# Rotary embedding of keys and queries: pair swap moved from TensorE matmuls to VectorE shuffles, with PE waits and sine table adapted

A Trainium2 kernel in raw Bass, reviewed for correctness before it was run.

## The reference

~~~python
import jax, jax.numpy as jnp
from jax import lax
import numpy as np
D_MODEL = 1024
BATCH = 1
SEQ = 128
DEPTH = 1
DEC_BATCH = 1
DEC_SEQ = 1024
PAST_LEN = 128
GRID_W = 64
HEAD_DIM = 64
ATTN_WIDTH = D_MODEL // 2
N_HEADS = ATTN_WIDTH // HEAD_DIM
N_KV_HEADS = max(N_HEADS // 4, 1)
Q_PER_KV = N_HEADS // N_KV_HEADS
KV_WIDTH = N_KV_HEADS * HEAD_DIM
CONV_WIDTH = D_MODEL - ATTN_WIDTH
CONV_K = 3
WINDOW = 128
BLOCK = 128
ROPE_BASE = 10000.0
AXIS_DIM = HEAD_DIM // 2
N_FREQ = AXIS_DIM // 2
N_GROUPS = 4
EXPERTS_PER_GROUP = 8
N_EXPERTS = N_GROUPS * EXPERTS_PER_GROUP
TOP_K = 2
D_EXPERT = D_MODEL // 4
IN_WIDTH = ATTN_WIDTH + 2 * KV_WIDTH + 3 * CONV_WIDTH
EPS = 1e-6
NEG = -1e30
SCALE = HEAD_DIM ** -0.5
kernel_name = "hybrid_swa_shortconv_hmoe_diffusion_step"
def rmsnorm(x, g):
    xf = x.astype(jnp.float32)
    y = xf * lax.rsqrt(jnp.mean(xf * xf, axis=-1, keepdims=True) + EPS)
    return (y * g.astype(jnp.float32)).astype(x.dtype)
def adaln(cvec, w_mod, b_mod):
    m = jax.nn.silu(cvec) @ w_mod + b_mod
    return jnp.split(m[:, None, :], 6, axis=-1)
def project(h, w_in):
    b, n, _ = h.shape
    cuts = np.cumsum([ATTN_WIDTH, KV_WIDTH, KV_WIDTH, CONV_WIDTH, CONV_WIDTH]).tolist()
    q, k, v, bg, cg, xin = jnp.split(h @ w_in, cuts, axis=-1)
    q = q.reshape(b, n, N_HEADS, HEAD_DIM)
    k = k.reshape(b, n, N_KV_HEADS, HEAD_DIM)
    v = v.reshape(b, n, N_KV_HEADS, HEAD_DIM)
    return q, k, v, bg, cg, xin
def short_conv_mixer(bg, cg, xin, conv_w, conv_b):
    u = cg * xin
    n = u.shape[1]
    pad = CONV_K // 2
    up = jnp.pad(u, ((0, 0), (pad, pad), (0, 0)))
    y = sum(up[:, j:j + n] * conv_w[j] for j in range(CONV_K)) + conv_b
    return bg * y
def _rot(x, ang):
    cos = jnp.cos(ang)[None, :, None, :].astype(x.dtype)
    sin = jnp.sin(ang)[None, :, None, :].astype(x.dtype)
    x1, x2 = x[..., :N_FREQ], x[..., N_FREQ:]
    return jnp.concatenate([x1 * cos - x2 * sin, x1 * sin + x2 * cos], axis=-1)
def axial_rope(x):
    n = x.shape[1]
    t = jnp.arange(n)
    inv = ROPE_BASE ** (-jnp.arange(N_FREQ, dtype=jnp.float32) / N_FREQ)
    rows = (t // GRID_W).astype(jnp.float32)
    cols = (t % GRID_W).astype(jnp.float32)
    return jnp.concatenate([_rot(x[..., :AXIS_DIM], rows[:, None] * inv),
                            _rot(x[..., AXIS_DIM:], cols[:, None] * inv)], axis=-1)
def _sink_col(sink, shape):
    sk = sink.astype(jnp.float32).reshape(N_KV_HEADS, Q_PER_KV, 1, 1)
    return jnp.broadcast_to(sk, shape[:-1] + (1,))
def context_attention(q, k, v, sink):
    b, s = q.shape[:2]
    nb = s // BLOCK
    qb = q.reshape(b, nb, BLOCK, N_KV_HEADS, Q_PER_KV, HEAD_DIM).transpose(1, 0, 2, 3, 4, 5)
    def one_block(qblk):
        sc = jnp.einsum('bqkgd,bskd->bkgqs', qblk, k, preferred_element_type=jnp.float32) * SCALE
        sc = jnp.concatenate([sc, _sink_col(sink, sc.shape)], axis=-1)
        p = jax.nn.softmax(sc, axis=-1)[..., :-1].astype(v.dtype)
        return jnp.einsum('bkgqs,bskd->bqkgd', p, v)
    o = lax.map(one_block, qb)
    return o.transpose(1, 0, 2, 3, 4, 5).reshape(b, s, ATTN_WIDTH)
def latent_attention(q, k, v, ck, cv, sink):
    b, n = q.shape[:2]
    nb = n // BLOCK
    qb = q.reshape(b, nb, BLOCK, N_KV_HEADS, Q_PER_KV, HEAD_DIM)
    def band(a):
        ap = jnp.pad(a, ((0, 0), (BLOCK, BLOCK), (0, 0), (0, 0)))
        ap = ap.reshape(b, nb + 2, BLOCK, N_KV_HEADS, HEAD_DIM)
        return jnp.concatenate([ap[:, :-2], ap[:, 1:-1], ap[:, 2:]], axis=2)
    kb, vb = band(k), band(v)
    blk = jnp.arange(nb)[:, None]
    qpos = blk * BLOCK + jnp.arange(BLOCK)[None, :]
    kpos = (blk - 1) * BLOCK + jnp.arange(3 * BLOCK)[None, :]
    mask = ((jnp.abs(qpos[:, :, None] - kpos[:, None, :]) <= WINDOW)
            & (kpos[:, None, :] >= 0) & (kpos[:, None, :] < n))
    s_loc = jnp.einsum('bnqkgd,bnskd->bnkgqs', qb, kb, preferred_element_type=jnp.float32) * SCALE
    s_loc = jnp.where(mask[None, :, None, None], s_loc, NEG)
    s_ctx = jnp.einsum('bnqkgd,bpkd->bnkgqp', qb, ck, preferred_element_type=jnp.float32) * SCALE
    sc = jnp.concatenate([s_loc, s_ctx, _sink_col(sink, s_loc.shape)], axis=-1)
    p = jax.nn.softmax(sc, axis=-1)
    n_loc = 3 * BLOCK
    n_ctx = ck.shape[1]
    p_loc = p[..., :n_loc].astype(v.dtype)
    p_ctx = p[..., n_loc:n_loc + n_ctx].astype(v.dtype)
    o = (jnp.einsum('bnkgqs,bnskd->bnqkgd', p_loc, vb)
         + jnp.einsum('bnkgqp,bpkd->bnqkgd', p_ctx, cv))
    return o.reshape(b, n, ATTN_WIDTH)
def hier_moe(h, w_coarse, b_coarse, w_fine, b_fine, w_gate, w_up, w_down):
    b, n, d = h.shape
    t = h.reshape(b * n, d)
    pg_all = jax.nn.softmax((t @ w_coarse + b_coarse).astype(jnp.float32), axis=-1)
    grp = jnp.argmax(pg_all, axis=-1)
    pg = jnp.max(pg_all, axis=-1)
    fine = (t @ w_fine + b_fine).astype(jnp.float32).reshape(-1, N_GROUPS, EXPERTS_PER_GROUP)
    fine = jnp.take_along_axis(fine, grp[:, None, None], axis=1)[:, 0]
    top_v, top_i = lax.top_k(fine, TOP_K)
    pe = jax.nn.softmax(top_v, axis=-1) * pg[:, None]
    eidx = grp[:, None] * EXPERTS_PER_GROUP + top_i
    gates = jnp.sum(jax.nn.one_hot(eidx, N_EXPERTS, dtype=jnp.float32) * pe[..., None], axis=1).astype(t.dtype)
    a = (jax.nn.silu(jnp.einsum('td,edf->tef', t, w_gate))
         * jnp.einsum('td,edf->tef', t, w_up) * gates[:, :, None])
    y = jnp.einsum('tef,efd->td', a, w_down)
    return y.reshape(b, n, d)
def trunk_layer(x, cvec, ctx_kv, w_mod, b_mod, norm1_g, w_in, conv_w, conv_b, sink,
                attn_out_g, conv_out_g, w_o, norm2_g, w_coarse, b_coarse, w_fine, b_fine,
                w_gate, w_up, w_down):
    sh1, sc1, g1, sh2, sc2, g2 = adaln(cvec, w_mod, b_mod)
    h = rmsnorm(x, norm1_g) * (1 + sc1) + sh1
    q, k, v, bg, cg, xin = project(h, w_in)
    if ctx_kv is None:
        attn = context_attention(q, k, v, sink)
    else:
        attn = latent_attention(axial_rope(q), axial_rope(k), v, ctx_kv[0], ctx_kv[1], sink)
    conv = short_conv_mixer(bg, cg, xin, conv_w, conv_b)
    mixed = jnp.concatenate([rmsnorm(attn, attn_out_g), rmsnorm(conv, conv_out_g)], axis=-1) @ w_o
    x = x + g1 * mixed
    h2 = rmsnorm(x, norm2_g) * (1 + sc2) + sh2
    x = x + g2 * hier_moe(h2, w_coarse, b_coarse, w_fine, b_fine, w_gate, w_up, w_down)
    return x, k, v
def setup_inputs(seed: int = 0) -> dict:
    key = jax.random.key(seed)
    ks = jax.random.split(key, 32)
    f32 = jnp.float32
    def nrm(k, shape, scale):
        return jax.random.normal(k, shape, f32) * scale
    L, D = DEPTH, D_MODEL
    return {
        "x_prompt": nrm(ks[0], (BATCH, SEQ, D), 1.0),
        "x_sample": nrm(ks[1], (DEC_BATCH, DEC_SEQ, D), 1.0),
        "cache_k": nrm(ks[2], (DEC_BATCH, DEPTH, PAST_LEN, N_KV_HEADS, HEAD_DIM), 1.0),
        "cache_v": nrm(ks[3], (DEC_BATCH, DEPTH, PAST_LEN, N_KV_HEADS, HEAD_DIM), 1.0),
        "c": nrm(ks[4], (DEC_BATCH, D), 1.0),
        "c_ctx": nrm(ks[5], (D,), 1.0),
        "w_mod": nrm(ks[6], (L, D, 6 * D), 0.5 * D ** -0.5),
        "b_mod": nrm(ks[7], (L, 6 * D), 0.02),
        "norm1_g": 1.0 + nrm(ks[8], (L, D), 0.02),
        "w_in": nrm(ks[9], (L, D, IN_WIDTH), D ** -0.5),
        "conv_w": nrm(ks[10], (L, CONV_K, CONV_WIDTH), CONV_K ** -0.5),
        "conv_b": nrm(ks[11], (L, CONV_WIDTH), 0.02),
        "sink": nrm(ks[12], (L, N_HEADS), 0.5),
        "attn_out_g": 1.0 + nrm(ks[13], (L, ATTN_WIDTH), 0.02),
        "conv_out_g": 1.0 + nrm(ks[14], (L, CONV_WIDTH), 0.02),
        "w_o": nrm(ks[15], (L, ATTN_WIDTH + CONV_WIDTH, D), (ATTN_WIDTH + CONV_WIDTH) ** -0.5),
        "norm2_g": 1.0 + nrm(ks[16], (L, D), 0.02),
        "w_coarse": nrm(ks[17], (L, D, N_GROUPS), D ** -0.5),
        "b_coarse": nrm(ks[18], (L, N_GROUPS), 0.01),
        "w_fine": nrm(ks[19], (L, D, N_EXPERTS), D ** -0.5),
        "b_fine": nrm(ks[20], (L, N_EXPERTS), 0.01),
        "w_gate": nrm(ks[21], (L, N_EXPERTS, D, D_EXPERT), D ** -0.5),
        "w_up": nrm(ks[22], (L, N_EXPERTS, D, D_EXPERT), D ** -0.5),
        "w_down": nrm(ks[23], (L, N_EXPERTS, D_EXPERT, D), D_EXPERT ** -0.5),
        "final_g": 1.0 + nrm(ks[24], (D,), 0.02),
    }
def reference(x_prompt, x_sample, cache_k, cache_v, c, c_ctx, w_mod, b_mod, norm1_g, w_in,
              conv_w, conv_b, sink, attn_out_g, conv_out_g, w_o, norm2_g, w_coarse, b_coarse,
              w_fine, b_fine, w_gate, w_up, w_down, final_g):
    yp = x_prompt
    new_ks, new_vs = [], []
    for l in range(DEPTH):
        yp, k_l, v_l = trunk_layer(
            yp, c_ctx[None], None, w_mod[l], b_mod[l], norm1_g[l], w_in[l], conv_w[l], conv_b[l],
            sink[l], attn_out_g[l], conv_out_g[l], w_o[l], norm2_g[l], w_coarse[l], b_coarse[l],
            w_fine[l], b_fine[l], w_gate[l], w_up[l], w_down[l])
        new_ks.append(k_l)
        new_vs.append(v_l)
    y_prompt = rmsnorm(yp, final_g)
    new_k = jnp.stack(new_ks, axis=1)
    new_v = jnp.stack(new_vs, axis=1)
    ys = x_sample
    for l in range(DEPTH):
        ys, _, _ = trunk_layer(
            ys, c, (cache_k[:, l], cache_v[:, l]), w_mod[l], b_mod[l], norm1_g[l], w_in[l],
            conv_w[l], conv_b[l], sink[l], attn_out_g[l], conv_out_g[l], w_o[l], norm2_g[l],
            w_coarse[l], b_coarse[l], w_fine[l], b_fine[l], w_gate[l], w_up[l], w_down[l])
    y_sample = rmsnorm(ys, final_g)
    return (y_prompt, y_sample, new_k, new_v)
_drawn_inputs = setup_inputs
def setup_inputs(seed=0):
    import zlib
    import numpy as np
    out = dict(_drawn_inputs(seed))
    spreads = {}
    factors = {'norm1_g': 3.063,
     'conv_b': 8.0,
     'sink': 64.0,
     'attn_out_g': 8.0,
     'conv_out_g': 5.815,
     'norm2_g': 3.738,
     'b_coarse': 6.193,
     'b_fine': 8.0,
     'final_g': 8.106,
     'cache_k': 8.0,
     'cache_v': 8.0}
    for name, (base, spread) in spreads.items():
        noise = np.random.default_rng([zlib.crc32(name.encode()), seed]).standard_normal(out[name].shape)
        drawn = base * np.exp(spread * noise) if base else spread * noise
        out[name] = __import__('jax').numpy.asarray(drawn.astype(out[name].dtype))
    for name, factor in factors.items():
        out[name] = (out[name] * factor).astype(out[name].dtype)
    return out
~~~

## The kernel before

This version passed the check below.

Parts that the change does not touch are left out, as marked.

~~~python
import concourse.bass as bass
from concourse import mybir
from contextlib import ExitStack
import numpy as np
P = 128
D = 1024
KD = D // P
N_LAT, N_CTX = 1024, 128
T = N_LAT + N_CTX
NT = T // P
NB = N_LAT // P
HD = 64
KV = 2
QG = 4
H = KV * QG
CG = 4
GROUPS, PER_GROUP = 4, 8
NE = GROUPS * PER_GROUP
TOPK = 2
FE = 256
NROUTE = GROUPS + NE
IN_CHUNKS = 3 * CG + QG + 2
MODS = 12
TG = 3
TGN = T // TG
EPS = 1e-6
NEG = -1e30
SCALE = HD ** -0.5
BIG = 1 << 20
ROUNDS = T // P
def build(nc, a):
    F32, F32R = mybir.dt.float32, mybir.dt.float32r
    I32, U32 = mybir.dt.int32, mybir.dt.uint32
    ACT, ALU = mybir.ActivationFunctionType, mybir.AluOpType
    AX = mybir.AxisListType.X
    ds = bass.ds
    root = ExitStack()
    def allocator(stack, side="left"):
        def sb(name, shape, dt=F32):
            return stack.enter_context(nc.sbuf_tensor(name, shape, dt, side=side))
        return sb
    def sem(name):
        return root.enter_context(nc.semaphore(name))
# ... lines 44 to 56 left out
    h2_rows = nc.dram_tensor("h2_rows", (T, D), F32, kind="Internal").ap()
    y_rows = nc.dram_tensor("y_rows", (T * TOPK, D), F32, kind="Internal").ap()
    mod_parts = nc.dram_tensor("mod_parts", (2, 4 * D), F32, kind="Internal").ap()
    mod_rows = nc.dram_tensor("mod_rows", (2, 3 * D), F32, kind="Internal").ap()
    mod_g2 = nc.dram_tensor("mod_g2", (1, 2 * D), F32, kind="Internal").ap()
    with root:
        sb = allocator(root)
        PS = root.enter_context(nc.psum_tensor("PS", [P, 8, 512], F32))
# ... lines 65 to 74 left out
        eps_col = sb("eps_col", [P, 1])
        chain = Chain(None, "s_chain")
        s_const = sem("s_const")
        s_ident = sem("s_ident")
# ... lines 79 to 82 left out
        HALF, FC = KD // 2 * 2 * FE, FE // P
# ... lines 84 to 92 left out
        with ExitStack() as same:
# ... lines 94 to 103 left out
            sb3("inv_row_room", [P, QG * P])
            sb3("below_band", [P, 2120 + 2 * N_LAT + 2 * P])
            band = sb3("band", [P, 7 * P])
            neg_sink = sb3("neg_sink", [P, H])
# ... lines 108 to 160 left out
        s_gemv2 = sem("s_gemv2")
        s_modp2 = sem("s_modp2")
        s_tap = sem("s_tap")
        s_y0 = sem("s_y0")
        s_ctx = sem("s_ctx")
        s_table = sem("s_table")
        s_raw = sem("s_raw")
        s_rot = sem("s_rot")
        s_rope = sem("s_rope")
        s_turned = sem("s_turned")
        s_nat = sem("s_nat")
        s_kvout = sem("s_kvout")
        s_sink = sem("s_sink")
# ... lines 174 to 189 left out
        with ExitStack() as same:
            modA = allocator(same, "right")("modA", [P, 2 * D])
        kT = sb23("kT", [P, T])
        v_nat = sb23("v_nat", [P, NT, P])
        ckT = sb23("ckT", [P, P])
        cv = sb23("cv", [P, P])
        qT = cat[:, 0:QG, :]
        with ExitStack() as st:
            sb2 = allocator(st)
# ... lines 199 to 201 left out
            with ExitStack() as same:
                sb1 = allocator(same)
                xn = [sb1(f"xn{i}", [P, D]) for i in range(2)]
                sqj = sb1("sqj", [P, D])
            work = [sb2(f"work{i}", [P, T]) for i in range(3)]
            rope_rot = sb2("rope_rot", [P, P])
            selcol = sb2("selcol", [P, 2])
# ... lines 209 to 225 left out
            NEXTRA = MODS - 4
            tables = sb2("tables", [P, 2 * N_LAT + 2 * P])
            cosT, sinT = tables[:, 0:N_LAT], tables[:, N_LAT:2 * N_LAT]
            xin_sb, u_sb, y_sb = work
            ck_raw = tables[:, 2 * N_LAT:2 * N_LAT + P]
            nat = tables[:, 2 * N_LAT + P:2 * N_LAT + 2 * P]
            sums_of = [modA[:].rearrange("p (j n) -> p j n", j=4),
                       mods[:, 2 * D:].rearrange("p (j n) -> p j n", j=4)]
            PAIRS = NEXTRA // 2
            PAIR_AT = [4, 7, 10, 15]
            HALVES_AT = {n: [(m, 0), (m, 1)] for m, n in enumerate([3, 4, 6, 7, 9, 10, 12])}
            HALVES_AT |= {13: [(7, 0)], 14: [(7, 1)]}
            EARLY = 6
            HEAD = EARLY * P
            XPART = [0, 0, 1, 1, 2, 2, 3, 3, 3]
            TAILS = [(0, slice(HEAD, N_LAT)), (1, slice(N_LAT, T))]
            NCONV = 3 * CG
            V_PARTS = [4, 4, 1]
            def banks(s):
                return PS[:, 3 * s:3 * s + 3, 0:TGN]
            def shift_of(s):
                return PS[:, 3 * s + 2, TGN:TGN + 2]
            def pieces(s, *aps):
                b = 3 * s + 2
                yield (1, PS[:, b, N_LAT - HEAD:TGN], *(ap[:, N_LAT:T] for ap in aps))
                yield (0, PS[:, b, 0:N_LAT - HEAD], *(ap[:, HEAD:N_LAT] for ap in aps))
                yield (0, PS[:, b - 2:b, 0:TGN], *(ap[:, 0:HEAD].rearrange(
                    "p (g n) -> p g n", g=2) for ap in aps))
            NBLK = NT
            NSTEP = NBLK * QG
            def key_blocks(b):
                return [b] if b == NB else [t for t in range(b - 1, b + 2) if 0 <= t < NB]
            def chunks_of(b):
                return 1 if b == NB else 1 + len(key_blocks(b))
            def mask_of(b):
                first = 0 if 0 < b < NB else 4 * P
                return band[:, first:first + chunks_of(b) * P]
            def att_sync(sp):
                def first_slice(s):
                    if s >= 2:
                        sp.wait_ge(s_gemv, s - 1)
                    sp.dma_start(wms[s % 2][:], a["w_mod"][s]).then_inc(s_wm[s % 2], 16)
                def chunk(n):
                    if n >= 2:
                        sp.wait_ge(s_wlo, n - 1)
                    sp.dma_start(w_raw[n % 2][:].rearrange("p k n -> p (k n)"), a["w_in"][n]
                                 ).then_inc(s_wi[n % 2], 16)
# ... lines 273 to 312 left out
                for n in range(4, IN_CHUNKS):
# ... lines 314 to 317 left out
                    if n == 8:
                        sp.dma_start(cosT, a["cos"]).then_inc(s_table, 16)
                        sp.dma_start(sinT, a["sin"]).then_inc(s_table, 16)
                        sp.dma_start(ck_raw, a["cache_k"]).then_inc(s_table, 16)
                sp.wait_ge(s_nat, 5)
                sp.dma_start(a["new_k"], nat[:, 0:P]).then_inc(s_kvout, 16)
                sp.dma_start(a["new_v"], v_nat[:, NB, :]).then_inc(s_kvout, 16)
# ... lines 325 to 334 left out
            def att_gpsimd(pool):
# ... lines 336 to 340 left out
                pool.memset(mods[:, 0:2 * D], 0.0).then_inc(s_modclear, 1)
                pool.wait_ge(s_modp2, PAIRS)
                for b in range(2):
                    for c in range(2):
# ... lines 345 to 396 left out
            def att_scalar(act):
# ... lines 398 to 415 left out
                def keep(t):
                    act.wait_ge(s_xT, t + 1)
                    for dst, src in turned_rows(t):
                        last = act.activation(dst, src, ACT.Copy)
                    last.then_inc(s_kept, 1)
                def h_head(k):
# ... lines 422 to 465 left out
                def evict(s, out):
# ... lines 467 to 469 left out
                    act.wait_ge(s_abias, taken_a[0])
                    for c, src, dst in pieces(s, out):
                        last = act.activation(dst, src, ACT.Identity, bias=bias_a[:, b, c:c + 1])
                    return last
                def take_xin(g):
# ... lines 475 to 492 left out
                for n in range(NCONV, IN_CHUNKS + 1):
# ... lines 494 to 497 left out
                    if n > NCONV:
# ... lines 499 to 501 left out
                        elif n == 14:
                            act.wait_ge(s_rope, 1)
                            act.wait_ge(s_turned, 1)
                        elif n == 15:
                            act.wait_ge(s_turned, 4)
                        else:
                            act.wait_ge(s_rope, n - 14)
                        evict((n - 1) % 2, work[0][:]).then_inc(s_raw, 1)
                def weigh(m, v):
                    b, slot, q = m // QG, 2 * (m % QG) + v, 2 * m + v
# ... lines 512 to 518 left out
                def take(m):
                    b, j, n = m // QG, m % QG, chunks_of(m // QG)
                    act.wait_ge(s_pT, 2 * m + 1)
                    if m == QG:
                        act.wait_ge(s_rope, 6)
                        act.wait_ge(s_kvout, 32)
                    if b >= 2:
# ... lines 526 to 532 left out
                for s in range(NSTEP + 2):
                    if s >= 2:
                        take(s - 2)
                    if s < NSTEP:
                        weigh(s, 0)
                        weigh(s, 1)
                    if s % QG == (1 if s < QG else 0) and s // QG < KD:
                        wo_high(s // QG)
                    if s == NSTEP - QG:
# ... lines 542 to 548 left out
            def att_vector(dve):
# ... lines 550 to 553 left out
                def norm(t):
# ... lines 555 to 558 left out
                    if t >= 2:
                        dve.wait_ge(s_xT, t - 1)
                    dve.tensor_scalar(xn[b][:], xs[:, t, :], ssq[b][:, 0:1], None,
                                      ALU.mult).then_inc(s_xn, 1)
                def low(n):
# ... lines 564 to 566 left out
                def keep(t):
                    dve.wait_ge(s_xT, t + 1)
                    for dst, src in turned_rows(t):
                        last = dve.tensor_copy(dst, src)
                    last.then_inc(s_keptd, 1)
                def mod_row(s, bank):
# ... lines 573 to 651 left out
                def keep_pair(p):
                    dve.wait_ge(s_gemv2, p + 1)
                    dst = mods[:, p * 512:p * 512 + 512]
                    dve.tensor_tensor(dst, PS[:, 6, :], dst, ALU.add).then_inc(s_modp2, 1)
                added = [0]
                def add_rows(m, h):
                    dve.wait_ge(s_wmh[h], 16 * (m + 1))
                    for k in range(4 * h, 4 * h + 4):
                        for c in range(2):
                            o = sums_of[m // 2 % 2][:, 2 * (m % 2) + c, :]
                            by = c_pad[:, k, c:c + 1]
                            if k == 0:
                                dve.tensor_scalar(o, wm[:, 0, :], by, None, ALU.mult
                                                  ).then_inc(s_acc, 1)
                            else:
# ... lines 667 to 671 left out
                def gated(s, out, other):
# ... lines 673 to 675 left out
                    dve.wait_ge(s_dbias, taken_d[0])
                    for c, src, by, dst in pieces(s, other, out):
                        last = dve.scalar_tensor_tensor(dst, src, bias_d[:, b, c:c + 1], by,
                                                        ALU.add, ALU.mult)
                    last.then_inc(s_taken, 1)
                dve.wait_ge(s_mod_bias2, 32)
                for n in range(2, NCONV):
# ... lines 683 to 687 left out
                    for m, h in HALVES_AT.get(n, []):
                        add_rows(m, h)
                        if n % 3 == 0 and h == 0:
                            low(n + 1)
                    if n % 3 == 2:
                        dve.wait_ge(s_xin, g + 1)
                        dve.wait_ge(s_proj, n)
                        gated((n - 1) % 2, u_sb[:], xin_sb[:])
                        dve.wait_ge(s_y0, g + 1)
                        w0, w2 = conv_w[:, 3 * g:3 * g + 1], conv_w[:, 3 * g + 2:3 * g + 3]
                        for m, (lo, hi, off, w) in enumerate([
                                (1, N_LAT, -1, w0), (N_LAT + 1, T, -1, w0),
                                (0, N_LAT - 1, 1, w2), (N_LAT, T - 1, 1, w2)]):
                            if m:
                                dve.wait_ge(s_tap, 4 * g + m)
                            dve.scalar_tensor_tensor(
                                y_sb[:, lo:hi], u_sb[:, lo + off:hi + off], w,
                                y_sb[:, lo:hi], ALU.mult, ALU.add).then_inc(s_tap, 1)
                        low(n + 1)
                        dve.wait_ge(s_tap, 4 * g + 4)
                        dve.wait_ge(s_proj, n + 1)
                        gated(n % 2, cat[:, QG + g, :], y_sb[:])
                turn = chain
                chain.eng = dve
                def rope(i, c, dst):
                    dve.wait_ge(s_raw, c + 1)
                    turn.link(dve.tensor_tensor(work[1][:, 0:N_LAT], work[0][:, 0:N_LAT],
                                                cosT, ALU.mult))
                    dve.wait_ge(s_rot, i + 1)
                    turn.link(dve.tensor_tensor(
                        work[2][:, 0:N_LAT].rearrange("p (a n) -> p a n", a=2),
                        PS[:, 6:8, :], sinT.rearrange("p (a n) -> p a n", a=2), ALU.mult))
                    turn.link(dve.tensor_copy(dst[:, N_LAT:T], work[0][:, N_LAT:T]))
                    dve.tensor_tensor(dst[:, 0:N_LAT], work[1][:, 0:N_LAT],
                                      work[2][:, 0:N_LAT], ALU.add).then_inc(s_rope, 1)
                def rope_half(h):
                    cols = slice(h * 512, h * 512 + 512)
                    dst = qT[:, 3, :]
                    dve.wait_ge(s_raw, 6)
                    turn.link(dve.tensor_tensor(work[1][:, cols], work[0][:, cols], cosT[:, cols],
                                                ALU.mult))
                    dve.wait_ge(s_rot, 5)
                    turn.link(dve.tensor_tensor(work[2][:, cols], PS[:, 6 + h, :], sinT[:, cols],
                                                ALU.mult))
                    if h:
                        turn.link(dve.tensor_copy(dst[:, N_LAT:T], work[0][:, N_LAT:T]))
                    dve.tensor_tensor(dst[:, cols], work[1][:, cols], work[2][:, cols], ALU.add
                                      ).then_inc(s_rope, 1)
                def turned_values(part):
                    dve.wait_ge(s_turned, part + 2)
                    first, nb = 4 * part, V_PARTS[part]
                    src = PS[:, 7 - part % 2, 0:nb * P].rearrange("p (b n) -> p b n", n=P)
                    dve.tensor_copy(v_nat[:, first:first + nb, :], src).then_inc(s_nat, 1)
                low(13)
                keep_pair(2)
                add_rows(6, 0)
                add_rows(6, 1)
                low(14)
                add_rows(7, 0)
                dve.wait_ge(s_table, 48)
                rope(0, 0, kT)
                dve.wait_ge(s_turned, 1)
                dve.tensor_copy(nat[:, 0:P], PS[:, 6, 0:P]).then_inc(s_nat, 1)
                dve.tensor_copy(ckT[:], PS[:, 6, P:2 * P]).then_inc(s_nat, 1)
                low(15)
                add_rows(7, 1)
                turned_values(0)
                turned_values(1)
                low(16)
                turned_values(2)
                rope(1, 2, qT[:, 0, :])
                low(17)
                keep_pair(3)
                rope(2, 3, qT[:, 1, :])
                dve.wait_ge(s_modrows, 64)
                dve.wait_ge(s_sink, 32)
                dve.tensor_scalar(neg_sink[:], neg_sink[:], -1.0, None, ALU.mult
                                  ).then_inc(s_sinkcol, 1)
                dve.wait_ge(s_sinkcol, 1)
                dve.tensor_copy(scores[:, :, 0:1], neg_sink[:].unsqueeze(2)
                                ).then_inc(s_sinkcol, 1)
                dve.wait_ge(s_sinkcol, 2)
                rope(3, 4, qT[:, 2, :])
                def negate(m, v):
                    b, slot, q = m // QG, 2 * (m % QG) + v, 2 * m + v
                    wide = chunks_of(b) * P
                    dve.wait_ge(s_score, 2 * m + 2)
                    if b:
                        dve.wait_ge(s_exp, q - H + 1)
                    dve.tensor_tensor_reduce(
                        out=scores[:, slot, 1:wide + 1], in0=PS[:, 2 * (m % 2) + v, 0:wide],
                        in1=mask_of(b), scale=-SCALE, scalar=neg_sink[:, slot:slot + 1],
                        op0=ALU.add, op1=ALU.min,
                        accum_out=neg_max[:, slot:slot + 1]).then_inc(s_masked, 1)
                def take(m):
                    b, j, n = m // QG, m % QG, chunks_of(m // QG)
                    dve.wait_ge(s_pT, 2 * m + 2)
                    if m == QG:
                        dve.wait_ge(s_kvout, 32)
                    if b >= 2:
                        dve.wait_ge(s_pv, b - 1)
# ... lines 789 to 800 left out
                for s in range(NSTEP + 6):
# ... lines 802 to 810 left out
                    if s == NSTEP - 3:
                        dve.wait_ge(s_chi, 1)
                        dve.tensor_tensor(cat_lo[0][:], tile(cat, 0), raw(cat_hi[0][:]),
                                          ALU.subtract).then_inc(s_clo, 1)
                    if s % QG == 1 and s > 2 * QG:
                        out(s // QG - 2)
            def att_tensor(pe):
                def turn(t):
                    pe.wait_ge(s_xn, t + 1)
                    if EARLY > t >= 2:
# ... lines 821 to 843 left out
                def products(n, k, gs):
                    b = n % 2
                    for g in gs:
# ... lines 847 to 852 left out
                        last = pe.matmul(o, w_lo[b][:, k, :], h_hi[:, k, tok],
                                         start=False, stop=k == KD - 1)
                    if k == KD - 1 and g == TG - 1:
                        last.then_inc(s_proj, 1)
                def project(n):
# ... lines 858 to 860 left out
                def pair_sum(p):
                    pe.wait_ge(s_acc, 32 * (p + 1))
                    if p:
                        pe.wait_ge(s_modp2, p)
                    for j in range(4):
                        last = pe.matmul(PS[32 * j:32 * j + 32, 6, :], ones[:, 0:32],
# ... lines 867 to 869 left out
                for t in range(EARLY):
                    turn(t)
                pe.wait_ge(s_cpad, 1)
                mod_sum(0, 4)
# ... lines 874 to 879 left out
                for k in range(KD):
# ... lines 881 to 889 left out
                    if k == 3:
                        turn(6)
                    if k == 4:
                        turn(7)
                    if k == 6:
                        turn(8)
                        pe.wait_ge(s_s1, 4)
                        mod_sum(2, 6)
# ... lines 898 to 902 left out
                for n in range(2):
                    for k in range(KD):
                        if n == 0:
                            pe.wait_ge(s_hlb, 2 * k + 2)
                            if k % 4 == 0:
                                pe.wait_ge(s_shiftlo, k // 4 + 1)
                        products(n, k, [TG - 1])
                for n in range(2, NCONV):
                    g = n // 3
                    if n % 3 == 0:
                        pe.wait_ge(s_taken, 2 * g - 1)
                    if n % 3 == 1:
                        pe.wait_ge(s_taken, 2 * g)
                    if n % 3 == 2:
                        pe.wait_ge(s_xin, g + 1)
                    project(n)
                    if n in PAIR_AT:
                        pair_sum(PAIR_AT.index(n))
                def rotate(i, c):
                    pe.wait_ge(s_raw, c + 1)
                    pe.wait_ge(s_rope, i)
                    if i == 1:
                        pe.wait_ge(s_nat, 5)
                    for half in range(2):
                        last = pe.matmul(PS[:, 6 + half, :], rope_rot[:],
                                         work[0][:, half * 512:half * 512 + 512],
                                         start=True, stop=True)
                    last.then_inc(s_rot, 1)
                def turn_keys():
                    pe.wait_ge(s_rope, 1)
                    pe.transpose(PS[:, 6, 0:P], work[0][:, N_LAT:T], ident[:])
                    pe.transpose(PS[:, 6, P:2 * P], ck_raw, ident[:]).then_inc(s_turned, 1)
                def turn_values(part):
                    if part == 0:
                        pe.wait_ge(s_raw, 2)
                    else:
                        pe.wait_ge(s_nat, part + 1)
                    for m in range(V_PARTS[part]):
                        t = 4 * part + m
                        last = pe.transpose(PS[:, 7 - part % 2, m * P:(m + 1) * P],
                                            work[0][:, t * P:(t + 1) * P], ident[:])
                    last.then_inc(s_turned, 1)
                pe.wait_ge(s_ctx, 32)
                for n in range(NCONV, IN_CHUNKS):
                    if n < 14:
                        pe.wait_ge(s_taken, n - 5)
                    else:
                        pe.wait_ge(s_raw, n - 13)
                    pe.wait_ge(s_wlo, n + 1)
                    for k in range(KD):
                        products(n, k, range(TG))
                        if n == 13 and k == 4:
                            pe.wait_ge(s_table, 48)
                            pe.wait_ge(s_modp2, 3)
                            rotate(0, 0)
                        if n == 14 and k == 1:
                            turn_keys()
                        if n == 14 and k == 5:
                            turn_values(0)
                            turn_values(1)
                        if n == 15 and k == 1:
                            turn_values(2)
                        if n == 16 and k == 1:
                            pe.wait_ge(s_rope, 2)
                            pair_sum(3)
                        if n == 16 and k == 5:
                            pe.wait_ge(s_modp2, 4)
                        if n >= 15 and k == 5:
                            rotate(n - 14, n - 13)
                def score(m):
                    b, g = m // QG, m % QG
                    if m >= 2:
                        pe.wait_ge(s_masked, 2 * m - 2)
                    if m == 1:
                        pe.wait_ge(s_raw, 6)
                    if m in (3, QG + 3):
                        pe.wait_ge(s_rope, 5 + m // QG)
                    kb = key_blocks(b)
                    own = kb[0] * P, (kb[-1] + 1) * P
                    parts = [(0, kT, own)] if b == NB else [(0, ckT, (0, P)), (P, kT, own)]
                    for o, keys, (lo, hi) in parts:
                        for v in range(KV):
                            r = slice(HD * v, HD * v + HD)
                            last = pe.matmul(PS[:, 2 * (m % 2) + v, o:o + hi - lo],
                                             cat[r, g, b * P:(b + 1) * P], keys[r, lo:hi],
                                             start=True, stop=True)
                            if o == parts[-1][0]:
                                last.then_inc(s_score, 1)
                def turn(m, v):
                    q = 2 * m + v
                    pe.wait_ge(s_norm, q + 1)
# ... lines 994 to 1000 left out
                def values(b, c):
                    n = chunks_of(b)
                    if c == 0:
                        for v in range(KV):
                            pe.wait_ge(s_pTs[v], QG * (b + 1))
                        if b >= 2:
                            pe.wait_ge(s_o, b - 1)
                    for v in range(KV):
                        r = slice(HD * v, HD * v + HD)
                        if b < NB and c == 0:
                            w = cv[:, r]
                        else:
                            w = v_nat[:, key_blocks(b)[c - 1 if b < NB else 0], r]
                        last = pe.matmul(PS[r, 6 + b % 2, :], w, pT[b % 2][:, c, v, :, :],
                                         start=c == 0, stop=c == n - 1)
                    if c == n - 1:
                        last.then_inc(s_pv, 1)
                for s in range(NSTEP + 6):
                    if s < NSTEP:
                        score(s)
                    if s == 1:
                        rotate(4, 5)
                    if 2 <= s < NSTEP + 2:
                        turn(s - 2, 0)
                        turn(s - 2, 1)
                    if s >= 6:
                        b, c = (s - 6) // QG, (s - 6) % QG
                        if c < chunks_of(b):
                            values(b, c)
                    if s == NSTEP + 2:
                        square_sums(pe, 0)
                    if NSTEP - 1 <= s < NSTEP + 3:
                        main_group(pe, 0, (s + 1 - NSTEP) // 2, (s + 1 - NSTEP) % 2)
        stack12.close()
        stack34 = ExitStack()
        sb34 = allocator(stack34)
        sb34("wo_hi_held", [P, KD, D], F32R)
        sb34("wo_lo_held", [P, KD, D], F32R)
        stack23.close()
        s_p4 = sem("s_p4")
# ... lines 1041 to 1097 left out
        with ExitStack() as st:
# ... lines 1099 to 1136 left out
            TABLE, WITHIN, TOTALS = 2 * NE, 4 * NE, 7 * NE
            LAST = NT - 1
            PLACED = 4
            GROUP_TILES = [(0, 2), (2, 2), (4, 2), (6, 3)]
            PLACE_AT = [0, 2, 0, 2]
            ATT_BANKS, CONV_BANKS = PS[:, 0:2, :], PS[:, 2:4, :]
            HALF_COLS = [slice(0, 512), slice(512, 1024)]
            HALF_CHUNKS = [slice(0, KD // 2), slice(KD // 2, KD)]
# ... lines 1145 to 1149 left out
            def mix_sync(sp):
# ... lines 1151 to 1163 left out
                def spread_rows(c):
                    sp.dma_start(rows[:, c, :, :].rearrange("p v n -> p (v n)"),
                                 mod_rows[c:c + 1, 0:3 * D].to_broadcast([P, 3 * D])
                                 ).then_inc(s_rows[c], 16)
                sp.wait_ge(s_rope, 6)
                sp.wait_ge(s_modrows, 64)
                spread_rows(0)
# ... lines 1171 to 1195 left out
            def mix_gpsimd(pool):
# ... lines 1197 to 1215 left out
                for n in range(3):
                    pool.indirect_dma_start(
                        out=xrows[:, n, :], out_offset=None, in_=h2_rows,
                        in_offset=bass.IndirectOffsetOnAxis(tabg[:, n:n + 1].bitcast(U32), 0),
                        bounds_check=T - 1, oob_is_err=False).then_inc(s_gx[n], 16)
# ... lines 1221 to 1554 left out
            def mix_tensor(pe):
# ... lines 1556 to 1563 left out
                def turn_chunks(t, ks):
# ... lines 1565 to 1567 left out
                    last.then_inc(s_h2T, 1)
                def turn(t):
                    pe.wait_ge(s_h2, t + 1)
                    if t:
# ... lines 1572 to 1695 left out
        LAP = (NE + 2) // 3
        HELD = NE - 1
        ORDER = [4, 5, 0, 1, 8, 6, 2, 3, 7]
        DVE_SUM = ORDER[1]
        POOL_SUMS = ORDER[2:7]
        with ExitStack() as st:
# ... lines 1702 to 1741 left out
            with nc.Block() as block:
# ... lines 1743 to 1939 left out
                def _(dve):
# ... lines 1941 to 1979 left out
                    def read_table(done):
# ... lines 1981 to 1989 left out
                        dve.tensor_copy(gtab[:], PS[:, 7, NE:2 * NE]).then_inc(s_tab, 1)
                        dve.tensor_scalar(of_ctx[:], PS[:, 7, 0:NE], float(TOPK * N_LAT), None,
                                          ALU.is_gt).then_inc(s_tab, 1)
                    dve.wait_ge(s_fronthi, fronthi_base + 1)
# ... lines 1994 to 2033 left out
                    def one_round(r):
                        dve.wait_ge(s_odone, NE * r + 1)
                        dve.tensor_scalar(slotf[:], slotf[:], float(P), None, ALU.subtract
                                          ).then_inc(s_shift, 1)
                        dve.wait_ge(s_shift, r + 1)
# ... lines 2039 to 2093 left out
                def _(pe):
# ... lines 2095 to 2097 left out
                    def turn_x(n):
# ... lines 2099 to 2102 left out
                        for k in range(KD):
                            last = pe.transpose(PS[:, 3 + k // 4, (k % 4) * P:(k % 4 + 1) * P],
                                                cols[:, k, :], ident[:])
                            if n == 0 and k == 3:
                                last.then_inc(s_front, 1)
                        last.then_inc(s_turnx, 1)
# ... lines 2109 to 2117 left out
                    def gate_up(n, h):
                        pe.wait_ge(s_lo, 2 * n + h + 1)
                        if n == 0 and h == 0:
                            pe.wait_ge(s_frontlo, frontlo_base + 1)
                        elif h == 0 or n == 0:
# ... lines 2123 to 2147 left out
                    def table():
                        for k in range(TOPK):
                            for t in range(NT):
                                last = pe.matmul(
                                    PS[:, 7, 0:2 * NE], match[:, k, t, :],
                                    entry[:, k, t, :, :].rearrange("p a e -> p (a e)"),
                                    start=k == 0 and t == 0, stop=k == TOPK - 1 and t == NT - 1)
                        last.then_inc(s_tabps, 1)
                    turn_x(0)
# ... lines 2157 to 2208 left out
                    def from_rows(i, t, first):
# ... lines 2210 to 2216 left out
                        for half in range(2):
                            for k in range(parts):
                                last = pe.matmul(PS[:, 2 * (i % 4) + half, :], ident[:],
                                                 yt[:, t, k, half * 512:half * 512 + 512],
                                                 start=first and k == 0,
                                                 stop=not first and k == parts - 1)
                        return last
                    def from_held(i, t, first):
# ... lines 2225 to 2247 left out
def kernel(**inputs):
# ... lines 2249 to 2264 left out
        head = head.reshape(-1, 2 * D)
        return np.concatenate([head, v[:, 2 * D:]], axis=1)
    w_mod = by_chunk(x["w_mod"][0]).reshape(P, KD, MODS, 512).transpose(2, 0, 1, 3)
    w_o = x["w_o"][0][np.concatenate([pair, np.arange(aw, aw + cw)])].reshape(KD, P, D)
    percol = np.concatenate([
        x["norm1_g"][0].reshape(P, KD),
        x["conv_w"][0].reshape(3, CG, P).transpose(2, 1, 0).reshape(P, 3 * CG),
        cols(x["conv_b"][0]),
        cols(x["attn_out_g"][0][pair]), cols(x["conv_out_g"][0])], axis=1)
    f = np.float32
    freq = (f(10000.0) ** (-np.arange(16, dtype=f) / f(16))).astype(f)
    tok = np.arange(N_LAT)
    ang = np.stack([(tok // 64).astype(f)[:, None] * freq, (tok % 64).astype(f)[:, None] * freq])
    ang = np.concatenate([ang, ang], axis=2).transpose(0, 2, 1).reshape(HD, N_LAT)
    cos, sin = (np.tile(fn(ang).astype(f), (KV, 1)) for fn in (np.cos, np.sin))
    rot = np.zeros((P, P), f)
    for b in range(P // 32):
        for i in range(16):
            rot[b * 32 + 16 + i, b * 32 + i] = -1
            rot[b * 32 + i, b * 32 + 16 + i] = 1
    q, m = np.arange(P)[:, None], np.arange(P)[None, :]
    free, before, after = np.zeros((P, P)), np.where(m >= q, 0, NEG), np.where(m <= q, 0, NEG)
    band = np.concatenate([free, before, free, after, free, free, after], axis=1).astype(f)
    selcol = np.zeros((P, 2), f)
    for j in range(4):
        for c in range(2):
            selcol[32 * j + c, c] = 1
    row_id = ((np.arange(NT)[None, None, :] * P + np.arange(P)[:, None, None]) * TOPK
              + np.arange(TOPK)[None, :, None] + 1).astype(f)
    slot_id = np.tile(np.arange(P, dtype=f), (P, 1))
    w_gu = np.concatenate([x["w_gate"][0].reshape(NE, P, KD, FE),
                           x["w_up"][0].reshape(NE, P, KD, FE)], axis=3)
    w_gu = w_gu.reshape(NE, P, 2, KD * FE).transpose(0, 2, 1, 3)
    erow = np.stack([np.arange(NE), np.arange(NE) // PER_GROUP]).astype(f)
    arrays = {
        "x_all": np.concatenate([x["x_sample"][0], x["x_prompt"][0]]).reshape(NT, P, D
                                                                              ).transpose(1, 0, 2),
        "cvec": np.stack([x["c"][0], x["c_ctx"]], axis=1).reshape(P, KD, 2),
        "w_mod": w_mod, "b_mod": np.repeat(by_chunk(x["b_mod"]), 2, axis=0), "w_in": w_in, "w_o": w_o,
        "percol": percol,
        "cache_k": x["cache_k"].reshape(P, P), "cache_v": x["cache_v"].reshape(P, P),
        "sink": x["sink"].reshape(KV, QG).T.reshape(1, H), "norm2_g": x["norm2_g"], "final_g": x["final_g"][None],
        "w_route": np.concatenate([x["w_coarse"][0], x["w_fine"][0]], 1).reshape(KD, P, NROUTE
                                                                              ).transpose(1, 0, 2),
        "b_route": np.concatenate([x["b_coarse"], x["b_fine"]], axis=1),
        "w_gu": w_gu,
        "w_down": x["w_down"][0].reshape(NE, P, FE // P * D),
        "ident": np.eye(P, dtype=f), "rope_rot": rot, "cos": cos, "sin": sin, "band": band,
        "before": (m > q).astype(f), "selcol": selcol, "row_id": row_id,
        "slot_id": slot_id, "erow": erow,
    }
# ... lines 2316 to 2318 left out
    a = {k[3:]: nc.dram_tensor(k, v.shape, mybir.dt.from_np(v.dtype), kind="ExternalInput").ap()
         for k, v in arrays.items()}
    a |= {k: nc.dram_tensor(k, s, mybir.dt.float32, kind="ExternalOutput").ap()
# ... lines 2322 to 2324 left out
    y = got["y_all"]
    return (y[N_LAT:][None], y[:N_LAT][None], got["new_k"].reshape(1, 1, N_CTX, KV, HD),
            got["new_v"].reshape(1, 1, N_CTX, KV, HD))
~~~

## The change

The rotary step swaps the two 16-row halves of every 32-partition group. Until now TensorE did this with a matmul against `rope_rot` into PSUM banks 6 and 7. For keys and the first three query chunks the swap becomes a `stream_shuffle` on VectorE, which takes those matmuls out of the projection loop and frees the two banks for transposes and sums. The minus sign moves from the rotation matrix into the sine table, so the shuffle and the one remaining matmul rotation (`rotate_last`) share the same tables.

~~~diff
--- before.py
+++ after.py
@@ -250,8 +250,9 @@
                 yield (1, PS[:, b, N_LAT - HEAD:TGN], *(ap[:, N_LAT:T] for ap in aps))
                 yield (0, PS[:, b, 0:N_LAT - HEAD], *(ap[:, HEAD:N_LAT] for ap in aps))
                 yield (0, PS[:, b - 2:b, 0:TGN], *(ap[:, 0:HEAD].rearrange(
                     "p (g n) -> p g n", g=2) for ap in aps))
+            SWAPPED = [(i + 16) % 32 for i in range(32)]
             NBLK = NT
             NSTEP = NBLK * QG
             def key_blocks(b):
                 return [b] if b == NB else [t for t in range(b - 1, b + 2) if 0 <= t < NB]
@@ -708,16 +709,14 @@
                         dve.wait_ge(s_proj, n + 1)
                         gated(n % 2, cat[:, QG + g, :], y_sb[:])
                 turn = chain
                 chain.eng = dve
-                def rope(i, c, dst):
+                def rope(c, dst):
                     dve.wait_ge(s_raw, c + 1)
-                    turn.link(dve.tensor_tensor(work[1][:, 0:N_LAT], work[0][:, 0:N_LAT],
-                                                cosT, ALU.mult))
-                    dve.wait_ge(s_rot, i + 1)
-                    turn.link(dve.tensor_tensor(
-                        work[2][:, 0:N_LAT].rearrange("p (a n) -> p a n", a=2),
-                        PS[:, 6:8, :], sinT.rearrange("p (a n) -> p a n", a=2), ALU.mult))
+                    turn.link(dve.stream_shuffle(work[2][:, 0:N_LAT], work[0][:, 0:N_LAT],
+                                                 SWAPPED))
+                    dve.tensor_tensor(work[1][:, 0:N_LAT], work[0][:, 0:N_LAT], cosT, ALU.mult)
+                    dve.tensor_tensor(work[2][:, 0:N_LAT], work[2][:, 0:N_LAT], sinT, ALU.mult)
                     turn.link(dve.tensor_copy(dst[:, N_LAT:T], work[0][:, N_LAT:T]))
                     dve.tensor_tensor(dst[:, 0:N_LAT], work[1][:, 0:N_LAT],
                                       work[2][:, 0:N_LAT], ALU.add).then_inc(s_rope, 1)
                 def rope_half(h):
@@ -725,9 +724,9 @@
                     dst = qT[:, 3, :]
                     dve.wait_ge(s_raw, 6)
                     turn.link(dve.tensor_tensor(work[1][:, cols], work[0][:, cols], cosT[:, cols],
                                                 ALU.mult))
-                    dve.wait_ge(s_rot, 5)
+                    dve.wait_ge(s_rot, 1)
                     turn.link(dve.tensor_tensor(work[2][:, cols], PS[:, 6 + h, :], sinT[:, cols],
                                                 ALU.mult))
                     if h:
                         turn.link(dve.tensor_copy(dst[:, N_LAT:T], work[0][:, N_LAT:T]))
@@ -744,9 +743,9 @@
                 add_rows(6, 1)
                 low(14)
                 add_rows(7, 0)
                 dve.wait_ge(s_table, 48)
-                rope(0, 0, kT)
+                rope(0, kT)
                 dve.wait_ge(s_turned, 1)
                 dve.tensor_copy(nat[:, 0:P], PS[:, 6, 0:P]).then_inc(s_nat, 1)
                 dve.tensor_copy(ckT[:], PS[:, 6, P:2 * P]).then_inc(s_nat, 1)
                 low(15)
@@ -754,21 +753,21 @@
                 turned_values(0)
                 turned_values(1)
                 low(16)
                 turned_values(2)
-                rope(1, 2, qT[:, 0, :])
+                rope(2, qT[:, 0, :])
                 low(17)
                 keep_pair(3)
-                rope(2, 3, qT[:, 1, :])
+                rope(3, qT[:, 1, :])
                 dve.wait_ge(s_modrows, 64)
                 dve.wait_ge(s_sink, 32)
                 dve.tensor_scalar(neg_sink[:], neg_sink[:], -1.0, None, ALU.mult
                                   ).then_inc(s_sinkcol, 1)
                 dve.wait_ge(s_sinkcol, 1)
                 dve.tensor_copy(scores[:, :, 0:1], neg_sink[:].unsqueeze(2)
                                 ).then_inc(s_sinkcol, 1)
                 dve.wait_ge(s_sinkcol, 2)
-                rope(3, 4, qT[:, 2, :])
+                rope(4, qT[:, 2, :])
                 def negate(m, v):
                     b, slot, q = m // QG, 2 * (m % QG) + v, 2 * m + v
                     wide = chunks_of(b) * P
                     dve.wait_ge(s_score, 2 * m + 2)
@@ -917,20 +916,20 @@
                         pe.wait_ge(s_xin, g + 1)
                     project(n)
                     if n in PAIR_AT:
                         pair_sum(PAIR_AT.index(n))
-                def rotate(i, c):
-                    pe.wait_ge(s_raw, c + 1)
-                    pe.wait_ge(s_rope, i)
-                    if i == 1:
-                        pe.wait_ge(s_nat, 5)
+                def rotate_last():
+                    pe.wait_ge(s_raw, 6)
+                    pe.wait_ge(s_modp2, 4)
                     for half in range(2):
                         last = pe.matmul(PS[:, 6 + half, :], rope_rot[:],
                                          work[0][:, half * 512:half * 512 + 512],
                                          start=True, stop=True)
                     last.then_inc(s_rot, 1)
                 def turn_keys():
-                    pe.wait_ge(s_rope, 1)
+                    pe.wait_ge(s_raw, 1)
+                    pe.wait_ge(s_modp2, 3)
+                    pe.wait_ge(s_table, 48)
                     pe.transpose(PS[:, 6, 0:P], work[0][:, N_LAT:T], ident[:])
                     pe.transpose(PS[:, 6, P:2 * P], ck_raw, ident[:]).then_inc(s_turned, 1)
                 def turn_values(part):
                     if part == 0:
@@ -950,26 +949,18 @@
                         pe.wait_ge(s_raw, n - 13)
                     pe.wait_ge(s_wlo, n + 1)
                     for k in range(KD):
                         products(n, k, range(TG))
-                        if n == 13 and k == 4:
-                            pe.wait_ge(s_table, 48)
-                            pe.wait_ge(s_modp2, 3)
-                            rotate(0, 0)
                         if n == 14 and k == 1:
                             turn_keys()
                         if n == 14 and k == 5:
                             turn_values(0)
                             turn_values(1)
                         if n == 15 and k == 1:
                             turn_values(2)
                         if n == 16 and k == 1:
-                            pe.wait_ge(s_rope, 2)
+                            pe.wait_ge(s_nat, 5)
                             pair_sum(3)
-                        if n == 16 and k == 5:
-                            pe.wait_ge(s_modp2, 4)
-                        if n >= 15 and k == 5:
-                            rotate(n - 14, n - 13)
                 def score(m):
                     b, g = m // QG, m % QG
                     if m >= 2:
                         pe.wait_ge(s_masked, 2 * m - 2)
@@ -1018,9 +1009,9 @@
                 for s in range(NSTEP + 6):
                     if s < NSTEP:
                         score(s)
                     if s == 1:
-                        rotate(4, 5)
+                        rotate_last()
                     if 2 <= s < NSTEP + 2:
                         turn(s - 2, 0)
                         turn(s - 2, 1)
                     if s >= 6:
@@ -2279,10 +2270,11 @@
     cos, sin = (np.tile(fn(ang).astype(f), (KV, 1)) for fn in (np.cos, np.sin))
     rot = np.zeros((P, P), f)
     for b in range(P // 32):
         for i in range(16):
-            rot[b * 32 + 16 + i, b * 32 + i] = -1
+            rot[b * 32 + 16 + i, b * 32 + i] = 1
             rot[b * 32 + i, b * 32 + 16 + i] = 1
+    sin = sin * np.where(np.arange(P) % 32 < 16, -1, 1).astype(f)[:, None]
     q, m = np.arange(P)[:, None], np.arange(P)[None, :]
     free, before, after = np.zeros((P, P)), np.where(m >= q, 0, NEG), np.where(m <= q, 0, NEG)
     band = np.concatenate([free, before, free, after, free, free, after], axis=1).astype(f)
     selcol = np.zeros((P, 2), f)
~~~

## The check

The check is the build for the chip, then a run in the instruction-level simulator with its race detector on. The run must end, and the outputs must be finite and agree with the reference within bounds. The ways it can end:

A. it passes
B. a data race: two accesses to the same memory (SBUF, PSUM or DRAM) that nothing orders, a PSUM bank conflict among them
C. a semaphore race: a wait that different increments can meet, or an increment or clear that is not ordered with a wait and can change what the wait sees
D. deadlock or hang: instructions wait on each other for ever, whether the build finds the cycle, the simulator stops, or the run times out
E. NaN or inf turns up in an output or on the way
F. wrong values: finite, but they differ from the reference by more than the check allows
G. a read of memory that was never written or still holds another tile's data, or an access out of bounds
H. the build refuses the kernel: no space, an operand or instruction that the hardware rules do not allow, or a check of the builder such as low-precision accumulation
I. the chip stops the program with an error

## The review, before the run

**PSUM banks 0 and 1 at the hand-over to `score` (least trusted).** Projection chunk n writes banks 3·(n%2) to 3·(n%2)+2, so chunk 16 fills banks 0–2. ScalarE drains it at its n=17 with `evict((n - 1) % 2, work[0][:]).then_inc(s_raw, 1)`, which makes `s_raw` 5. That evict first waits `s_rope` ≥ 3 (`n - 14`), which is the end of `rope(3, qT[:, 1, :])`.

After the projection loop TensorE runs `score(0)`, which writes `PS[:, 2 * (m % 2) + v, ...]`, that is banks 0 and 1, columns 0–383. The last piece of the evict reads exactly those columns: `PS[:, b - 2:b, 0:TGN]` with b=2.

`score(0)` has no wait of its own. `s_raw` ≥ 6 applies only to m == 1, and `s_masked` only from m = 2. In the old code the order came from `rotate(3, 4)` at n=17, k=5, whose `pe.wait_ge(s_raw, c + 1)` was `s_raw` ≥ 5. The change deletes that call.

The remaining TensorE waits do not replace it:
- The n=17 top waits are `s_raw` ≥ 4 (chunk 15 evicted) and `s_wlo` ≥ 18 (`low(17)`).
- On VectorE, `low(17)` comes before `keep_pair(3)` and `rope(3, ...)`, and the evict of chunk 16 needs that rope. So `s_wlo` 18 cannot imply the evict.
- `pair_sum(3)` waits `s_nat` 5, `s_acc` 128 and `s_modp2` 3, all earlier than that rope.
- `rotate_last`, with `s_raw` ≥ 6, runs at s=1, after both `score(0)` and `score(1)`.

So a TensorE write and a ScalarE read of the same PSUM words have no ordering path. The 72 or so matmuls of chunk 17 may give the evict time to finish, but that is timing and not order. The Trainium skill's PSUM page says different-engine accesses to one bank and quadrant need a semaphore guard. A happens-before detector should report it.

**Operands of `score(0)`.** `s_raw` ≥ 4 follows ScalarE's `s_rope` ≥ 2, so kT and query chunk 0 are complete. ckT is covered by `s_nat` 5. Safe.

**Banks 6 and 7.**
- `turn_keys` waits `s_modp2` 3, so `keep_pair(2)` has read bank 6.
- `turn_values(1)` waits `s_nat` 2, and `turn_values(2)` waits `s_nat` 3.
- `pair_sum(3)` waits `s_nat` 5, and `rotate_last` waits `s_modp2` 4.
- `values` starts at s=6, behind `s_rope` 5 in `score(3)`; bank 7 follows `s_rope` 6.

All are ordered.

**`rope` on VectorE.** The shuffle into work[2] is linked before the sine multiply reads it. The two multiplies are not linked individually, but the linked `tensor_copy` after them is later on the same in-order engine. Its wait covers them before the add, so the same-engine read-after-write hazard on the Trainium skill's VectorE page is closed.

**work[0] reuse.** ScalarE waits `s_rope` 1 and `s_turned` 1, then `s_turned` 4, then `s_rope` 2, 3 and 4, before each overwrite. `s_raw` 6 implies `s_rope` 4, so dropping that wait from `rotate_last` is harmless.

**Counts and deadlock.** `s_rot` is now incremented once, and both `rope_half` calls wait 1. `s_rope` still reaches 4 and then 6. `low(14)` precedes `rope(0, kT)`, so TensorE can reach `turn_keys` and give `s_turned` 1. No cycle found.

**Numerics.** `SWAPPED` is its own inverse, so mask direction does not matter. The swap with negated sine on rows 0–15 of each 32 gives x1·cos − x2·sin and x2·cos + x1·sin. The symmetric `rot` agrees for `rope_half`. The sine table stays float32.

**Build.** `stream_shuffle` on 128 partitions of fp32 SBUF, with a 32-entry mask and separate output, looks legal. This is a small remaining risk.

Chances: A 0.10, B 0.78, C 0.02, D 0.02, E 0.01, F 0.02, G 0.01, H 0.03, I 0.01.

Forecast: B

## The result

The version failed with a data race.

~~~text
PsumBankConflict: PSUM bank conflict (core 0): PE WRITE(PS) and the earlier Activation READ(PS) both use PSUM bank 0, partitions 0-31, and nothing orders them: the earlier instruction is Activation instruction #109 and engine PE is only synchronized with Activation instructions through #105. Two engines may not access one 2048-byte PSUM bank within the same 32-partition quadrant at the same time, reads included and whether or not their bytes overlap (here partitions 0-127 on Activation and 0-127 on PE): the bank is one single-ported RAM per partition and the hardware does not arbitrate. On trn2 the NEFF runs to completion and NRT reports TRAINIUM_NC_ERROR_TYPE_PSUM_COLLISION (NRT_EXEC_COMPLETED_WITH_ERR, code 1004), a colliding read can return corrupted data and a colliding Activation or DVE write is mostly dropped; measured for every pairing of a PE write, an Activation read or write and a DVE read or write in one block, clean across quadrants and across banks. Order the two with a semaphore wait, or put them on different banks. (neuron-cc's scheduler fences such pairs, in a pass concourse does not run; Tile serializes the accesses to each PSUM bank.)
Prior Instruction I-1328 : ACT Activation out=[dt.float32@work0_set:[[1152, 128], [1, 768]]] in=[dt.float32@PS_set:[[4096, 128], [512, 2], [1, 384]], dt.float32@bias_a_set:[[4, 128], [1, 1]], 1, 0] func=ActivationFunctionType.Identity  update:S[s_raw]++1
Current Instruction I-6115 :  PE Matmult out=[dt.float32@PS_set:[[4096, 128], [1, 128]]] in=[dt.float32@ckT_set:[[128, 64], [1, 128]], dt.float32@cat_set:[[9216, 64], [1, 128]]] start_tensor_calc=True stop_tensor_calc=True tile_size=(64, 128) tile_position=(0, 0) 
~~~

## The repair

A later version passed the same check. Against the failing version:

~~~diff
--- before.py
+++ after.py
@@ -958,20 +958,20 @@
                         if n == 15 and k == 1:
                             turn_values(2)
                         if n == 16 and k == 1:
                             pe.wait_ge(s_nat, 5)
                             pair_sum(3)
                 def score(m):
                     b, g = m // QG, m % QG
                     if m >= 2:
                         pe.wait_ge(s_masked, 2 * m - 2)
-                    if m == 1:
-                        pe.wait_ge(s_raw, 6)
+                    if m < 2:
+                        pe.wait_ge(s_raw, 5 + m)
                     if m in (3, QG + 3):
                         pe.wait_ge(s_rope, 5 + m // QG)
                     kb = key_blocks(b)
                     own = kb[0] * P, (kb[-1] + 1) * P
                     parts = [(0, kT, own)] if b == NB else [(0, ckT, (0, P)), (P, kT, own)]
                     for o, keys, (lo, hi) in parts:
                         for v in range(KV):
                             r = slice(HD * v, HD * v + HD)
                             last = pe.matmul(PS[:, 2 * (m % 2) + v, o:o + hi - lo],
~~~

## Why

The fault is an ordering that a deleted call had supplied. The change removes the lines `if n >= 15 and k == 5:` and `rotate(n - 14, n - 13)` from TensorE's projection loop. At n = 17 that call was `rotate(3, 4)`, whose first line `pe.wait_ge(s_raw, c + 1)` meant `s_raw` ≥ 5. Its direct use was to see projection chunk 16 in `work[0]` before the rotation matmul. It was also the only wait on TensorE that put ScalarE's read of chunk 16 from banks 0 to 2 before `score(0)`.

The counts are as follows. ScalarE increments `s_raw` once per evicted chunk, from chunk 12 on, so the evict of chunk 16 raises it to 5. Chunk 16 is even, so its products lie in banks 0 to 2. The last of the three pieces in `evict` is `PS[:, b - 2:b, 0:TGN]` with b = 2: banks 0 and 1, 384 columns each. This is the prior instruction of the message, with input `[[4096, 128], [512, 2], [1, 384]]` and the update `S[s_raw]++1`.

TensorE's last `s_raw` wait in the loop is now `pe.wait_ge(s_raw, n - 13)`, which at n = 17 asks for 4. After the loop comes `score(0)`. It has no wait of its own, because `s_raw` ≥ 6 applied only to m == 1, `s_masked` starts at m = 2 and `s_rope` at m = 3. Its first matmul takes `ckT` and `cat` into bank 0, which is the current instruction of the message.

The other waits do not fill the gap. The evict of chunk 16 itself waits for `s_rope` ≥ 3, the end of `rope(3, qT[:, 1, :])`. On VectorE that rope stands after `low(17)` and `keep_pair(3)`, so `s_wlo` ≥ 18 on TensorE does not imply it. `rotate_last` does wait for `s_raw` ≥ 6, but it stands after `score(0)` and `score(1)`. Hence "engine PE is only synchronized with Activation instructions through #105" while the read is #109.

The repair replaces `if m == 1:` and its wait by `if m < 2:` and `pe.wait_ge(s_raw, 5 + m)`. For m = 0 this asks for 5, so the evict of chunk 16 has finished before bank 0 or 1 is written. For m = 1 it still asks for 6, as before; `score(1)` writes banks 2 and 3, of which bank 2 held the last third of chunk 16 and bank 3 the first third of chunk 17. This cures the race, since a semaphore now orders the read before the write. It closes no cycle: `s_raw` 5 needs `s_rope` 3, and `rope(3, ...)` needs only TensorE work that stands before `score(0)`.

That hunk is the whole repair, and the version with it passed. So the shuffle, the signed sine table, the symmetric `rot`, the reduced `s_rot` counts and the new waits in `turn_keys` and before `pair_sum(3)` have nothing to do with the failure.

The message does not say whether the two accesses overlapped in simulated time. It says that nothing ordered them.

## On a chip

Yes, it could do harm: the Trainium skill's PSUM page says that a TensorE write colliding with a ScalarE read in one bank and quadrant is not arbitrated, ends with status 1004 and mostly gives the reader wrong data. By the code, a `score(0)` that ran early enough would also overwrite chunk 16's projection before ScalarE copied it out. Whether the two would meet in time on a chip is not shown.

## The review in hindsight

The review was right and named the exact pair that the tool reports. The deciding step was to ask what else the deleted `rotate(3, 4)` had ordered: "The change deletes that call." It then went through the remaining TensorE waits one by one and showed that none of them orders the evict before `score(0)`. Noting that `low(17)` precedes `rope(3, ...)` on VectorE was essential, because `s_wlo` 18 otherwise looks like a path to the evict.

It also kept the duration of chunk 17's matmuls apart from an ordering, and the tool's wording agrees with that. Its safe verdicts on the shuffle, banks 6 and 7, the counts and the numerics are borne out by the repaired version, which passes with those lines unchanged.

## What to carry to other kernels

When work leaves an engine's instruction stream, list every wait that goes with it and ask what later instructions of that engine relied on it, beyond the removed work's own operands. Here a wait meant for a matmul operand in SBUF also guarded two PSUM banks. For each PSUM bank that passes from one phase to the next, find the wait that orders the last read by another engine before the first new write, and check its value against the increment of that very read. A long run of matmuls in between is not an order.
